# A change to a kernel

A Trainium2 kernel in Tile. Each change is traced through the code before it is run; then its result is given, and at the end why.

## The inputs

From the reference program:

~~~python
D_MODEL = 1024
BATCH = 1
SEQ = 256
DEPTH = 2
CHUNK = 64
HEAD_DIM = 128
MIX_WIDTH = D_MODEL
RET_WIDTH = MIX_WIDTH // 2
SB_WIDTH = MIX_WIDTH - RET_WIDTH
N_RET_HEADS = RET_WIDTH // HEAD_DIM
N_SB_HEADS = SB_WIDTH // HEAD_DIM
D_FF = ((8 * D_MODEL // 3 + 255) // 256) * 256
SB_BLOCK = 128
ROPE_BASE = 10000.0
EPS = 1e-6
IN_WIDTHS = (RET_WIDTH, RET_WIDTH, RET_WIDTH, RET_WIDTH, SB_WIDTH, SB_WIDTH, SB_WIDTH)
IN_WIDTH = sum(IN_WIDTHS)
IN_SPLITS = tuple(int(c) for c in np.cumsum(IN_WIDTHS)[:-1])
HEAD_DIM_2 = 64
ROPE_THETA = 10000.0
NEG_INF = -1e30
Q_BLOCK = 128
MLA_HEADS = 8
MLA_Q_RANK = 256
MLA_KV_RANK = 128
MLA_NOPE_DIM = 64
MLA_ROPE_DIM = 32
MLA_V_DIM = 64
DIL_PATTERNS = ((128, 1), (512, 4), (2048, 16))
DIL_HEADS_PER_GROUP = 4
DIL_HEADS = DIL_HEADS_PER_GROUP * len(DIL_PATTERNS)
BAND_BLOCK = 128
NA_HEADS = 8
NA_KH = 8
NA_KW = 16
GRID_W = 64
N_BRANCH = 3
D_FF_2 = -(-(8 * D_MODEL) // (3 * 256)) * 256
B_COLS = 3 * DIL_HEADS * HEAD_DIM_2
def setup_inputs(seed=0):
    out = dict(first_inputs(seed))
    for name, value in second_inputs(seed + 1).items():
        if name != "x":
            out[name + "_2"] = value
    return out
def setup_inputs(seed=0):
    import zlib
    import numpy as np
    out = dict(_drawn_inputs(seed))
    spreads = {}
    factors = {'ret_norm_g': 4.667,
     'sb_norm_g': 2.686,
     'g_mix_2': 8.0,
     'g_q_2': 8.0,
     'g_kv_2': 8.0,
     'rpb_2': 3.756,
     'g_ffn_2': 5.224,
     'g_final_2': 5.465}
    for name, (base, spread) in spreads.items():
        noise = np.random.default_rng([zlib.crc32(name.encode()), seed]).standard_normal(out[name].shape)
        drawn = base * np.exp(spread * noise) if base else spread * noise
        out[name] = __import__('jax').numpy.asarray(drawn.astype(out[name].dtype))
    for name, factor in factors.items():
        out[name] = (out[name] * factor).astype(out[name].dtype)
    return out
~~~

## The kernel

This version passes the check below. Parts that the changes do not touch are left out, as marked.

~~~python
import math
from contextlib import ExitStack
import numpy as np
import concourse.bacc as bacc
import concourse.bass as bass
import concourse.tile as tile
from concourse import mybir
from concourse.bass_utils import run_bass_kernel_spmd
F32 = mybir.dt.float32
F32R = mybir.dt.float32r
BF16 = mybir.dt.bfloat16
AF = mybir.ActivationFunctionType
# ... lines 13 to 15 left out
S = 256
D = 1024
DEPTH = 2
FF = 2816
NKT = D // 128
NFT = FF // 128
EPS = 1e-6
NEG = -1e30
CW = 1024
TOK = np.array([(p // 64) + 4 * (p % 64) for p in range(S)])
def lay_tm(w, n=512):
    k, c = w.shape
    kt = k // 128
    g = min(CW // n, kt)
    out = []
    if g == kt and CW // (n * g) > 1:
        m = CW // (n * g)
# ... lines 33 to 36 left out
    for c0 in range(0, c, n):
        for k0 in range(0, kt, g):
            a = w[k0 * 128:(k0 + g) * 128, c0:c0 + n].reshape(-1, 128, n)
            out.append(np.ascontiguousarray(a.transpose(1, 0, 2)).reshape(128, -1))
    return out
def lay_fm(w):
    return lay_tm(w, 128)
def lay_all(d):
    ch = []
    for l in range(DEPTH):
        w = d["w_in"][l]
        rq, rk, rv, rg, sq, sk, sv = (w[:, 512 * i:512 * (i + 1)] for i in range(7))
        ch += lay_tm(sv) + lay_fm(sq) + lay_fm(sk) + lay_tm(rq) + lay_tm(rk) + lay_tm(rv) + lay_tm(rg)
# ... lines 50 to 52 left out
    for l in range(DEPTH):
# ... lines 54 to 56 left out
        ch += lay_tm(qkv_b[:, :512]) + lay_fm(cq) + lay_fm(ckv)
        ch += lay_fm(np.concatenate([np.zeros((D, 64), w.dtype), kr, kr[:, 16:], kr[:, :16]], 1))
# ... lines 59 to 63 left out
        ch += lay_tm(uq, 512)
        ukv = d["w_ukv_2"][l].reshape(128, 8, 128)
        ch.append(np.concatenate([ukv[:, :, :64].reshape(128, 512), ukv[:, :, 64:].reshape(128, 512)], 1))
        ga, gb, gc = (gates[:, D * i:D * (i + 1)] for i in range(3))
        ch += lay_fm(gb) + lay_fm(qkv_c[:, :512]) + lay_fm(qkv_c[:, 512:1024]) + lay_tm(qkv_c[:, 1024:])
        ch += lay_fm(d["w_pb_2"][l]) + lay_fm(ga) + lay_fm(d["w_pa_2"][l]) + lay_fm(gc) + lay_fm(d["w_pc_2"][l])
        ch += lay_fm(d["w_o_2"][l])
        ch += lay_ffn(d["w1_2"][l], d["w3_2"][l], d["w2_2"][l])
    sizes = [c.shape[1] for c in ch]
# ... lines 73 to 80 stand in the diff
    cs = np.clip(c - 8, 0, 48)
    dr = r[None, :] - r[:, None] + 7
    dc = c[None, :] - c[:, None] + 15
    inside = (c[None, :] >= cs[:, None]) & (c[None, :] < cs[:, None] + 16)
    a = rpb[:, :, dr, np.clip(dc, 0, 30)]
    a = np.where(inside[None, None], a, np.asarray(NEG, rpb.dtype))
    return np.ascontiguousarray(a.reshape(DEPTH, 8, 2, 128, S).transpose(0, 1, 3, 2, 4))
def lay_gains(d):
    rows, at = [], {}
    for name in ("norm1_g", "norm2_g", "ret_norm_g", "sb_norm_g", "final_g", "g_mix_2", "g_q_2", "g_kv_2", "g_ffn_2", "g_final_2"):
        g = d[name].reshape(-1, 128)
        at[name] = sum(len(r) for r in rows)
        rows.append(g)
    return np.ascontiguousarray(np.concatenate(rows).T), at
# ... lines 95 to 100 left out
def constants():
# ... lines 102 to 120 left out
    cos, sin = np.concatenate([c, c], 1).T, np.concatenate([-s, s], 1).T
# ... lines 122 to 131 left out
    for d in (com, b1, b2, b3):
        at, o = {}, 0
        for k, v in d.items():
            at[k] = (o, v.shape[1])
            o += v.shape[1]
        out.append((np.ascontiguousarray(np.concatenate([v.astype(np.float32) for v in d.values()], 1)), at))
    return out
class Pair:
    def __init__(self, hi, lo):
        self.hi, self.lo = hi, lo
    def __getitem__(self, at):
# ... lines 143 to 148 stand in the diff
        self.gat = at["gains"]
        pool = lambda n, b, **k: ctx.enter_context(tc.tile_pool(name=n, bufs=b, **k))
        self.const = pool("const", 1)
        self.wp = pool("wp", 1)
        self.act = pool("act", 1)
        self.sm = pool("sm", 3)
        self.ps = pool("ps", 1, space=PSUM)
        self.k = {}
        self.next_raw = self.next_split = self.next_use = 0
        self.off = np.concatenate([[0], np.cumsum(np.array(sizes) * 128)])
        self.raw, self.pair = {}, {}
        self.left = []
        self.rope_eng = self.nc.vector
    RAW, HI, LO = 4, 6, 6
    CUT = 512
    def fetch(self, upto):
        nc = self.nc
        while self.next_raw < min(upto, len(self.sizes)):
            i = self.next_raw
            n = self.sizes[i]
            t = self.wp.tile([128, CW], F32, tag="raw", bufs=self.RAW, name="raw")
# ... lines 170 to 173 left out
    def split(self, upto):
        nc = self.nc
        while self.next_split < min(upto, len(self.sizes)):
# ... lines 177 to 180 left out
            hi = self.wp.tile([128, CW], F32R, tag="hi", bufs=self.HI, name="hi")
            lo = self.wp.tile([128, CW], F32R, tag="lo", bufs=self.LO, name="lo")
            for c in range(0, n, self.CUT):
                c = slice(c, min(n, c + self.CUT))
                nc.scalar.copy(out=hi[:, c], in_=raw[:, c])
                nc.vector.tensor_tensor(out=lo[:, c], in0=raw[:, c], in1=hi[:, c].bitcast(F32), op=ALU.subtract)
            self.pair[i] = Pair(hi, lo)
            self.next_split += 1
    def chunk(self, inner, ahead=4):
        i = self.next_use
        self.split(i + 1 + ahead)
        self.fetch(i + 4 + ahead)
        self.next_use += 1
        n = self.sizes[i]
        return self.pair.pop(i)[:, :n].rearrange("p (k n) -> p k n", n=inner)
    def mm3(self, out, l, r, start, stop):
        mm = self.nc.tensor.matmul
        mm(out, l.hi, r.hi, start=start, stop=False, skip_group_check=True)
        mm(out, l.hi, r.lo, start=False, stop=False, skip_group_check=True)
# ... lines 200 to 210 stand in the diff
            for k in range(min(g, nk - k0)):
                for i in range(2):
                    self.mm3(out[i][:, :n], xT[:, k0 + k, 128 * i:128 * (i + 1)], c[:, k, :], k0 + k == 0, k0 + k == nk - 1)
            if then and k0 == self.STATS * g:
# ... lines 215 to 243 stand in the diff
            nc.scalar.copy(out=out.hi, in_=ps)
            nc.vector.tensor_tensor(out=out.lo, in0=ps, in1=out.hi.bitcast(F32), op=ALU.subtract)
        else:
            nc.scalar.mul(out=out.hi, in_=ps, mul=scale)
# ... lines 248 to 253 stand in the diff
    def rsqrt(self, out, ssq, n):
        nc = self.nc
        w = ssq.shape[-1]
        t = self.sm.tile([128, 8], F32, tag="rs", name="rs")
        nc.vector.tensor_scalar(out=t[:, :w], in0=ssq, scalar1=1.0 / n, scalar2=EPS, op0=ALU.mult, op1=ALU.add)
        nc.gpsimd.tensor_tensor(out=out, in0=t[:, :w], in1=self.mh[:, :w], op=ALU.pow)
    def load_const(self, name, pool):
        arr = self.a[name]
        t = pool.tile([128, arr.shape[1]], F32, tag=name, name=name)
        self.nc.sync.dma_start(out=t, in_=arr)
        for k, (o, n) in self.at[name].items():
            self.k[k] = t[:, o:o + n]
    def transposes(self, src, tag):
        b = self.bank(tag).rearrange("p (k t) -> p k t", k=4)
        for k in range(4):
            self.nc.tensor.transpose(b[:, k, :], src[:, 128 * k:128 * (k + 1)], self.k["ident"])
        return b
    URGENT = 400
# ... lines 272 to 280 stand in the diff
        if n["last"]:
            self.norm_squares(n, m)
            for j in (m, m + 1):
                self.nc.scalar.mul(out=n["y"][:, j, :], in_=self.x[:, j, :], mul=n["g"][:, j:j + 1])
            return
        self.norm_pair(n, m)
        self.norm_squares(n, m)
    def norm_pair(self, n, m):
        nc = self.nc
        for j in (m, m + 1):
            x, o = self.x[:, j, :], n["T"][:, j, :]
# ... lines 292 to 295 left out
            nc.scalar.mul(out=o.hi, in_=x, mul=g)
            nc.vector.scalar_tensor_tensor(out=o.lo, in0=x, scalar=g, in1=o.hi.bitcast(F32), op0=ALU.mult, op1=ALU.subtract)
    def norm_squares(self, n, m):
        nc = self.nc
        for i, acc in enumerate(n["acc"]):
            sq = self.act.tile([128, 2, S], F32, tag="sq", bufs=2, name="sq")
            if i:
                for j in (0, 1):
                    nc.scalar.activation(out=sq[:, j, :], in_=self.x[:, m + j, :], func=AF.Square, scale=n["inner"][:, m + j:m + j + 1])
            else:
                self.squares = nc.scalar.activation(out=sq, in_=self.x[:, m:m + 2, :], func=AF.Square).ins
            s0, s1 = sq[:, 0, :], sq[:, 1, :]
# ... lines 308 to 310 left out
            if m == 0:
                nc.gpsimd.tensor_tensor(out=acc, in0=s0, in1=s1, op=ALU.add)
            else:
                for t in (s0, s1):
                    nc.gpsimd.tensor_tensor(out=acc, in0=acc, in1=t, op=ALU.add)
    def norm_sums(self, n):
        b = self.bank("pt")
        for i, acc in enumerate(n["acc"]):
            for j in range(2):
                self.mm(b[:, 2 * i + j:2 * i + j + 1], acc[:, 128 * j:128 * (j + 1)], self.k["ones"][:, 0:1], start=(i + j == 0))
        for t in n.get("rest", ()):
            for j in range(2):
                self.mm(b[:, j:j + 1], t[:, 128 * j:128 * (j + 1)], self.k["ones"][:, 0:1], start=False)
        return b
    def norm_cols(self, n):
        nc = self.nc
        b = self.norm_sums(n)
        if n["inner"] is None:
            n["rs"] = self.sm.tile([128, 2], F32, tag="rr", name="rr")
            self.rsqrt(n["rs"], b[:, 0:2], D)
            return
        r = self.sm.tile([128, 8], F32, tag="rf", name="rf")
        self.rsqrt(r[:, 0:2], b[:, 0:2], D)
        nc.gpsimd.tensor_tensor(out=r[:, 2:4], in0=r[:, 0:2], in1=r[:, 0:2], op=ALU.mult)
        nc.vector.tensor_tensor(out=r[:, 2:4], in0=b[:, 2:4], in1=r[:, 2:4], op=ALU.mult)
        self.rsqrt(r[:, 4:6], r[:, 2:4], D)
        rs = self.sm.tile([128, 2], F32, tag="rr", name="rr")
        nc.gpsimd.tensor_tensor(out=rs, in0=r[:, 4:6], in1=r[:, 0:2], op=ALU.mult)
        n["rs"], n["r"] = rs, r
    def norm_end(self, n):
# ... lines 341 to 345 left out
        R = self.act.tile([128, S], F32, tag="R", name="R")
        nc.scalar.copy(out=R, in_=rows[:, 0, :])
        for m in range(NKT):
            nc.vector.scalar_tensor_tensor(out=self.x[:, m, :], in0=self.x[:, m, :], scalar=n["inner"][:, m:m + 1], in1=rows[:, 1, :], op0=ALU.mult, op1=ALU.mult)
        return rs, R
    def add(self, b, m, n, R=None):
        nc = self.nc
        with self.tc.high_priority(offset=self.URGENT):
# ... lines 354 to 375 stand in the diff
        b = self.half("pt")
        for n, (rs, o) in enumerate(cols):
            for i in range(2):
                dg = self.act.tile([128, 128], F32, tag="diag", bufs=2, name="diag")
                nc.vector.tensor_scalar(out=dg, in0=self.k["ident"], scalar1=rs[:, o + i:o + i + 1], scalar2=None, op0=ALU.mult)
                self.mm(b[:, n, 128 * i:128 * (i + 1)], self.k["ones"], dg, start=(n + i == 0))
        return b
    def row(self, rs):
        b = self.row_bcast([(rs, 0)])
        r = self.act.tile([128, S], F32, tag="R", name="R")
        self.nc.scalar.copy(out=r, in_=b[:, 0, :])
        return r
    def ffn(self, n, nxt):
# ... lines 389 to 424 stand in the diff
        hd = 512 // nh
        v = ps.rearrange("p (h x) -> p h x", h=nh)
        bc = lambda t: t[:, hd * i:hd * (i + 1)].unsqueeze(1).to_broadcast([128, nh, hd])
        a = pool.tile([128, 512], F32, tag="p", bufs=2, name="ra")
        b = pool.tile([128, 512], F32, tag="pT", bufs=2, name="rb")
        for t, tab in ((a, cc), (b, ss)):
            nc.vector.scalar_tensor_tensor(out=t.rearrange("p (h x) -> p h x", h=nh), in0=v, scalar=rs[:, i:i + 1], in1=bc(tab), op0=ALU.mult, op1=ALU.mult)
        av, bv = (t.rearrange("p (h e d) -> p h e d", h=nh, e=2) for t in (a, b))
        self.rope_eng.tensor_tensor(out=av, in0=av, in1=bv[:, :, ::-1, :], op=ALU.add)
        return a
    def mixer1(self, l, n, nxt):
        nc = self.nc
        with self.tc.tile_pool(name="mix1", bufs=1) as pool:
            k = self.k
            xT = n["T"]
            first = self.tm(xT, NKT, then=lambda: self.norm_cols(n))
            rn, R = self.norm_end(n)
            mixT = self.pair_tile(pool, [128, NKT, S], "mixT")
# ... lines 443 to 450 left out
            def value(name, banks=None):
                t = pool.tile([128, 2, 512], F32, tag=name, name=name)
                for i, b in enumerate(banks or self.tm(xT, NKT)):
                    nc.scalar.mul(out=t[:, i, :], in_=b, mul=rn[:, i:i + 1])
                return t
            sv = value("sv", first)
            if l:
              with self.tc.issue_after(self.squares):
                self.nc.scalar.preload_act_table_set("natural_log_exp_and_others")
            sT = []
            Rb = R.unsqueeze(1).to_broadcast([128, 2, S])
# ... lines 462 to 469 stand in the diff
                c = slice(128 * h, 128 * (h + 1))
                self.mm(ov[:, 2 * e, :], w[:, 0:128], v[:, 0, c], start=(e == 0))
                self.mm(ov[:, 2 * e + 1, :], w[:, 128:256], v[:, 0, c], start=False, stop=False)
                self.mm(ov[:, 2 * e + 1, :], w[:, 256:384], v[:, 1, c], start=False)
            def heads_T(o, kt, name):
                b = self.bank("pt").rearrange("p (k t) -> p k t", k=4)
                for j in range(4):
                    nc.tensor.transpose(b[:, j, :], o[:, j, :], k["ident"])
# ... lines 478 to 481 left out
            def stick(hp):
                ov = self.bank("ov").rearrange("p (a t) -> p a t", a=4)
                for e in range(2):
                    h = 2 * hp + e
                    z = self.bank("sc")
                    zz = z[:, :384]
                    self.mm(z[:, 0:256], sk[:, h, 0:128], sq[:, h, :], stop=False)
                    self.mm(z[:, 256:384], sk[:, h, 128:256], sq[:, h, 128:256], start=False, stop=False)
                    self.mm(z[:, 0:128], self.identb, self.smaskb, start=False, stop=False)
                    self.mm(z[:, 256:384], self.identb, self.smaskb, start=False, stop=False)
                    m = pool.tile([128, 384], F32, tag="m", bufs=2, name="m")
                    na = pool.tile([128, 384], F32, tag="na", bufs=2, name="na")
                    nc.vector.tensor_scalar(out=m, in0=zz, scalar1=0.0, scalar2=None, op0=ALU.max)
                    nc.vector.scalar_tensor_tensor(out=na, in0=m, scalar=-2.0, in1=zz, op0=ALU.mult, op1=ALU.add)
                    nc.scalar.activation(out=na, in_=na, func=AF.Exp)
                    nc.scalar.activation(out=na, in_=na, func=AF.Ln, bias=k["ones"][:, 0:1])
                    mp = self.pair_tile(pool, [128, 384], "mp", bufs=2)
                    nc.vector.tensor_tensor(out=m, in0=m, in1=na, op=ALU.add)
                    nc.scalar.copy(out=mp.hi, in_=m)
                    nc.vector.tensor_tensor(out=mp.lo, in0=m, in1=mp.hi.bitcast(F32), op=ALU.subtract)
                    for t in (mp.hi, mp.lo):
                        self.mm(zz, self.tnegr, t, start=False, stop=False)
                    self.mm(z[:, 128:256], k["nones"], m[:, 256:384], start=False, stop=True)
                    w = pool.tile([128, 384], F32, tag="w", bufs=2, name="w")
                    self.last_exp = nc.scalar.activation(out=w, in_=zz, func=AF.Exp).ins
                    pv(ov, e, w, sv, h)
                q = pool.tile([128, 512], F32, tag="osq", name="osq")
                nc.scalar.activation(out=q, in_=ov.rearrange("p a t -> p (a t)"), func=AF.Square)
# ... lines 510 to 513 left out
                o = pool.tile([128, 4, 128], F32, tag="o", bufs=2, name="o")
                nc.vector.tensor_tensor(out=o, in0=ov, in1=rs.unsqueeze(2).to_broadcast([128, 4, 128]), op=ALU.mult)
# ... lines 516 to 521 left out
            for nm in ("rq", "rk"):
                t = pool.tile([128, 4, S], F32, tag=nm, name=nm)
                for i, b in enumerate(self.tm(xT, NKT)):
                    a = self.rope_tm(b, i, k["cc1"], k["ss1"], 4, pool, rn)
                    bt = self.transposes(a, "pt")
                    nc.scalar.copy(out=t[:, :, 128 * i:128 * (i + 1)], in_=bt)
# ... lines 528 to 530 left out
            def retention(hp):
                ov = self.bank("ov").rearrange("p (a t) -> p a t", a=4)
                for e in range(2):
                    h = 2 * hp + e
                    z = self.bank("sc")
                    self.mm(z[:, 0:256], rk[:, h, 0:128], rq[:, h, :])
                    self.mm(z[:, 256:384], rk[:, h, 128:256], rq[:, h, 128:256], start=False)
                    w = pool.tile([128, 384], F32, tag="w", bufs=2, name="w")
                    nc.vector.tensor_tensor(out=w, in0=z[:, :384], in1=k["dec"][:, 384 * h:384 * (h + 1)], op=ALU.mult)
                    pv(ov, e, w, rv, h)
# ... lines 541 to 543 left out
                for j in range(4):
                    nc.vector.bn_stats(out=st[:, j, :], in_=ov[:, j, :])
# ... lines 546 to 548 left out
                o = pool.tile([128, 4, 128], F32, tag="o", bufs=2, name="o")
                for j in range(4):
                    nc.vector.tensor_scalar(out=o[:, j, :], in0=ov[:, j, :], scalar1=mv[:, j, 0:1], scalar2=rs[:, j:j + 1], op0=ALU.subtract, op1=ALU.mult)
                return o
            def retention_gate(hp, o):
                gv = gt[:, :, 256 * hp:256 * (hp + 1)].rearrange("p i (h d) -> p h i d", h=2)
                ow = o.rearrange("p (h i) d -> p h i d", h=2)
                nc.vector.tensor_tensor(out=ow, in0=ow, in1=gv, op=ALU.mult)
                heads_T(o, 2 * hp, "ret_norm_g")
            os = [retention(hp) for hp in range(2)]
            gt = pool.tile([128, 2, 512], F32, tag="gt", name="gt")
            for i, b in enumerate(self.tm(xT, NKT)):
                with self.tc.issue_after(self.last_exp):
# ... lines 562 to 568 stand in the diff
                for j, b in enumerate(banks):
                    c = self.columns(4)
                    for e in range(2):
                        for kt in range(4):
                            self.mm3(b[:, e, :], c[:, e, kt, :], mixT[:, part + kt, :], part == 4 and e + kt == 0, part == 0 and kt == 3)
                    if part == 0:
                        self.add(b, 2 * j, n2)
            return n2
    def mixer2(self, l, n, nxt):
        nc = self.nc
        k = self.k
        with self.tc.tile_pool(name="mix2", bufs=1) as pool:
            xT = n["T"]
            first = self.tm(xT, NKT, then=lambda: self.norm_cols(n))
            rs, R = self.norm_end(n)
            Rb = R.unsqueeze(1).to_broadcast([128, 2, S])
            rh = self.sm.tile([128, 4], F32, tag="rh", name="rh")
            nc.gpsimd.tensor_scalar(out=rh[:, 0:2], in0=rs, scalar1=0.5, scalar2=None, op0=ALU.mult)
            nc.gpsimd.tensor_tensor(out=rh[:, 2:4], in0=rs, in1=rs, op=ALU.mult)
# ... lines 588 to 590 left out
            def qk_b(n, banks=None):
                for i, b in enumerate(banks or self.tm(xT, NKT)):
                    a = self.rope_tm(b, i, k["cc2"], k["ss2"], 8, pool, rs)
                    bt = self.transposes(a, "pt")
                    c = slice(128 * i, 128 * (i + 1))
                    nq = max(0, min(4, 6 - 4 * n))
                    if nq:
                        nc.scalar.copy(out=qd[:, 4 * n:4 * n + nq, c], in_=bt[:, :nq, :])
                    if nq < 4:
                        p0 = 4 * n + nq - 6
                        u = kdv[:, p0:p0 + 4 - nq, :, c]
                        nc.scalar.copy(out=u[0:64, :, 0, :], in_=bt[0:64, nq:, :])
                        nc.vector.tensor_copy(out=u[64:128, :, 1, :], in_=bt[64:128, nq:, :])
            qk_b(0, first)
            cq = self.fm2(xT, "sc")
            ck = self.fm2(xT, "sc")
            early = pool.tile([128, 8, S], F32, tag="mg", name="early")
            lat, sq, kr = early[:, 0:3, :], early[:, 3:6, :], early[:, 6, :]
            nc.scalar.activation(out=sq[:, 0:2, :], in_=cq, func=AF.Square)
            nc.scalar.activation(out=sq[:, 2, :], in_=ck[:, 0, :], func=AF.Square)
            for j in range(3):
                nc.scalar.mul(out=lat[:, j, :], in_=cq[:, j, :] if j < 2 else ck[:, 0, :], mul=self.gains("g_q_2", l, 2)[:, j:j + 1] if j < 2 else self.gains("g_kv_2", l, 1))
            nc.vector.tensor_tensor(out=kr, in0=ck[:, 1, :], in1=k["tabk"], op=ALU.mult)
            nc.gpsimd.tensor_tensor(out=kr, in0=kr, in1=R, op=ALU.mult)
            qk_b(1)
            st = self.bank("pt")
            for j, i in ((0, 0), (0, 1), (1, 0), (1, 1)):
                kts = (0, 1) if j == 0 else (2,)
                for m in kts:
                    self.mm(st[:, 2 * j + i:2 * j + i + 1], sq[:, m, 128 * i:128 * (i + 1)], k["ones"][:, 0:1], start=(m == 0 and i == 0), stop=m == kts[-1])
            rl = self.sm.tile([128, 4], F32, tag="rl", name="rl")
            ms = self.sm.tile([128, 4], F32, tag="ms", name="ms")
            for j, n in enumerate((256, 128)):
                c = slice(2 * j, 2 * j + 2)
                nc.vector.tensor_tensor(out=ms[:, c], in0=st[:, c], in1=rh[:, 2:4], op=ALU.mult)
                self.rsqrt(rl[:, c], ms[:, c], n)
                nc.gpsimd.tensor_tensor(out=rl[:, c], in0=rl[:, c], in1=rs, op=ALU.mult)
            qk_b(2)
            Rl = self.row_bcast([(rl, 0), (rl, 2)])
            for j in range(3):
                nc.vector.tensor_tensor(out=lat[:, j, :], in0=lat[:, j, :], in1=Rl[:, j // 2, :], op=ALU.mult)
            latT = Pair(*(pool.tile([128, 3, S], F32R, tag="lat" + t, name="lat" + t) for t in "hl"))
            nc.scalar.copy(out=latT.hi, in_=lat)
            nc.vector.tensor_tensor(out=latT.lo, in0=lat, in1=latT.hi.bitcast(F32), op=ALU.subtract)
            yT = {}
            def softmax_bank(z, scale, groups, bias=None, den=None):
# ... lines 637 to 639 left out
                p = pool.tile([128, 512], F32, tag="p", bufs=2, name="p")
# ... lines 641 to 643 left out
                else:
                    src = p
                    for e in range(n):
                        c = slice(w * e, w * (e + 1))
                        nc.vector.tensor_tensor_reduce(out=p[:, c], in0=z[:, c], in1=bias[e], op0=ALU.add, op1=ALU.max, scale=1.0, scalar=-3e38, accum_out=mx[:, e:e + 1])
                nm = self.sm.tile([128, 2], F32, tag="nm", name="nm")
                nc.vector.tensor_scalar(out=nm[:, :n], in0=mx[:, :n], scalar1=-scale, scalar2=None, op0=ALU.mult)
# ... lines 651 to 654 left out
            def p_T(p):
                b = self.transposes(p, "pt")
                t = pool.tile([128, 4, 128], F32, tag="pT", bufs=2, name="pT")
                nc.vector.tensor_copy(out=t, in_=b)
                return t
            def finish(ov, den, nh, i, name):
                rd = self.sm.tile([128, 8], F32, tag="rd", name="rd")
                nc.vector.reciprocal(out=rd[:, :nh], in_=den)
                y = pool.tile([128, 8, 64], F32, tag="y", name="y")
                nc.vector.tensor_tensor(out=y[:, :nh, :], in0=ov[:, :64 * nh].rearrange("p (h d) -> p h d", d=64), in1=rd[:, :nh].unsqueeze(2).to_broadcast([128, nh, 64]), op=ALU.mult)
                b = self.bank("pt").rearrange("p (k t) -> p k t", k=4)
                n = nh // 2
# ... lines 667 to 673 stand in the diff
                    ov = self.bank("ov")
                    den = self.sm.tile([128, 8], F32, tag="den", name="den")
                    for hp in range(4):
                        z = self.bank("sc")
                        for e in range(2):
                            h = 2 * hp + e
                            self.mm(z[:, S * e:S * (e + 1)], qT[:, qsel(h), 128 * i:128 * (i + 1)], kT[:, h, :], start=(e == 0))
                        bias = bias_of(hp, i) if bias_of else None
                        p = softmax_bank(z, scale, (0, 1), bias, [den[:, 2 * hp + e:2 * hp + e + 1] for e in range(2)])
                        t = p_T(p)
                        for e in range(2):
                            h = 2 * hp + e
                            for m in range(2):
                                self.mm(ov[:, 64 * h:64 * (h + 1)], t[:, 2 * e + m, :], v[:, m, 64 * h:64 * (h + 1)], start=(h == 0 and m == 0), stop=(m == 1))
                    finish(ov, den, 8, i, name)
            def dilated():
                for i in range(2):
                    own = slice(128 * i, 128 * (i + 1))
                    ov = self.bank("ov")
                    den = self.sm.tile([128, 8], F32, tag="den", name="den")
                    for s in range(4):
                        z = self.bank("sc")
                        self.mm(z[:, 0:256], qd[:, s // 2, own], kd[:, s, :])
                        self.mm(z[:, 256:384], qd[:, 2 + s // 2, own], kd[:, 4 + s, own], start=False)
                        self.mm(z[:, 384:512], qd[:, 4 + s // 2, own], kd[:, 8 + s, own], start=False)
                        p = softmax_bank(z, 0.125, (0,), [k["dmask"][:, 512 * i:512 * (i + 1)]], [den[:, s:s + 1]])
                        t = p_T(p)
                        for j, (m, h) in enumerate(((0, s), (1, s), (i, 4 + s), (i, 8 + s))):
                            self.mm(ov[:, 64 * s:64 * (s + 1)], t[:, j, :], vd[:, m, 64 * h:64 * (h + 1)], start=(s == 0 and j == 0), stop=(j == 3))
                    finish(ov, den[:, :4], 4, i, "b")
            bias_t = {}
            def na_bias(hp, i):
                if (hp, i) not in bias_t:
                    t = pool.tile([128, 2, S], F32, tag="bias", bufs=3, name="bias")
                    nc.sync.dma_start(out=t, in_=self.a["bias"][l, 2 * hp:2 * hp + 2, :, i, :].rearrange("h p s -> p h s"))
                    bias_t[hp, i] = t
                t = bias_t.pop((hp, i))
                return [t[:, e, :] for e in range(2)]
            def gates():
# ... lines 713 to 732 stand in the diff
                        with self.tc.high_priority(offset=self.URGENT):
                            nc.vector.tensor_tensor(out=t, in0=c, in1=t, op=ALU.add)
                            self.evac_pair(t, to[:, m:m + 2, :], scale=0.5)
            for i, b in enumerate(self.tm(xT, NKT)):
                nc.scalar.mul(out=vd[:, i, :512], in_=b, mul=rs[:, i:i + 1])
# ... lines 738 to 745 stand in the diff
            kav = ka.rearrange("p (a b) s -> p a b s", b=2)
            for e, p in ((0, slice(64, 128)), (1, slice(0, 64))):
                nc.scalar.copy(out=kav[p, :, e, :], in_=kb[p, :S].unsqueeze(1).to_broadcast([64, 4, S]))
            tq = k["tabq"].rearrange("p (a t) -> p a t", a=2)
# ... lines 750 to 756 stand in the diff
                            self.mm3(b[:, e, :], w[:, m, col], latT[:, m, :], e == 0 and m == 0, m == 1)
                    h = 4 * c + 2 * j
# ... lines 759 to 781 stand in the diff
            for i, b in enumerate(self.tm(xT, NKT)):
                nc.scalar.mul(out=vn[:, i, :], in_=b, mul=rs[:, i:i + 1])
# ... lines 784 to 794 stand in the diff
        nc = self.nc
        self.x = self.act.tile([128, NKT, S], F32, tag="x", name="x")
        nc.scalar.preload_act_table_set("natural_log_exp_and_others")
        load = lambda m: nc.sync.dma_start(out=self.x[:, m:m + 2, :], in_=self.a["x"][:, m:m + 2, :])
        load(0)
        self.gcols = self.const.tile([128, self.a["gains"].shape[1]], F32, tag="gcols", name="gcols")
        nc.sync.dma_start(out=self.gcols, in_=self.a["gains"])
        self.mh = self.const.tile([128, 8], F32, tag="mh", name="mh")
# ... lines 803 to 805 left out
        b = self.bank("ov")
        for _ in range(self.WARM):
            self.mm(b, warm[:, :128], warm)
        g2 = self.const.tile([128, NKT], F32, tag="g2", name="g2")
        nc.vector.tensor_tensor(out=g2, in0=self.gains("final_g"), in1=self.gains("g_mix_2", 0), op=ALU.mult)
# ... lines 811 to 821 left out
        with self.tc.tile_pool(name="c1", bufs=1) as pool:
            for m in range(0, NKT, 2):
# ... lines 824 to 827 left out
            for m in range(0, NKT, 2):
                self.norm_pair(n, m)
                self.split(m // 2 + 1)
            for m in range(0, NKT, 2):
# ... lines 832 to 839 left out
        with self.tc.tile_pool(name="c2", bufs=1) as pool:
# ... lines 841 to 854 left out
    def final(self, n):
# ... lines 856 to 858 left out
        R = self.row_bcast([(rs, 0)])[:, 0, :].unsqueeze(1).to_broadcast([128, 2, S])
        Rs = self.act.tile([128, S], F32, tag="R", name="R")
        nc.scalar.copy(out=Rs, in_=R[:, 0, :])
        for m in range(0, NKT, 2):
            y = n["y"][:, m:m + 2, :]
            if m == 2:
                nc.gpsimd.tensor_tensor(out=y, in0=y, in1=Rs.unsqueeze(1).to_broadcast([128, 2, S]), op=ALU.mult)
            else:
                nc.vector.tensor_tensor(out=y, in0=y, in1=R, op=ALU.mult)
            (nc.scalar if m in (2, 6) else nc.sync).dma_start(out=self.a["out"][:, m:m + 2, :], in_=y)
def arrays_of(d):
    w, sizes = lay_all(d)
    gains, gat = lay_gains(d)
    x = np.ascontiguousarray(d["x"].reshape(S, D)[TOK].T.reshape(NKT, 128, S).transpose(1, 0, 2))
    arrays = {"w": w, "x": x, "gains": gains, "bias": lay_bias(d["rpb_2"])}
    at = {"gains": gat}
# ... lines 875 to 878 left out
def build(nc, arrays, sizes, at, **kw):
    a = {n: nc.dram_tensor(n, v.shape, mybir.dt.from_np(v.dtype), kind="ExternalInput").ap() for n, v in arrays.items()}
    a["out"] = nc.dram_tensor("out", (128, NKT, S), F32, kind="ExternalOutput").ap()
# ... lines 882 to 884 left out
def unlay(got):
    out = np.empty((S, D), got.dtype)
    out[TOK] = got.transpose(1, 0, 2).reshape(D, S).T
# ... lines 888 to 890 left out
    arrays, sizes, at = arrays_of(d)
# ... lines 892 to 895 left out
~~~

## The check

Each version is built for the chip and then run in the instruction-level simulator with its race detector on. The run must end, and the outputs must be finite and agree with the reference within bounds. A version can fail by a data race, a semaphore race, a deadlock, NaN or inf, wrong values, a read of memory that it has not written, or a refusal by the build. The simulator fills memory that was never written with NaN and refuses most reads of bytes that still belong to an earlier tile. Tile gives a tile its slot at its first write; tiles of one tag take their slots in the order in which the code first writes them, while other ready work may be reordered; a deadlock over slots is found when the kernel is built. The race detector takes semaphore waits and drains, with what follows from them, as order. Queue order serves between TensorE's matmuls and transposes, except in the row-tile case below; on another engine it does not order a compute instruction's write after an earlier compute instruction's read, whatever the distance. It also counts as data races, when nothing orders them, two engines on one PSUM bank and 32-partition quadrant, reads included; two matmuls from different row tiles of one tiling mode into one bank and quadrant; and two Pool instructions in which different Q7 cores both read or both write the same 16 partitions, the cores being counted from each operand's start partition. A wait on an engine's compute instruction covers its earlier compute instructions. Most reads of SBUF or PSUM bytes last written under another tensor's name are refused, padding included.

## Change 1, to the kernel above

~~~diff
--- before.py
+++ after.py
@@ -73,8 +73,9 @@
     return np.concatenate([c.reshape(-1) for c in ch]), sizes
 def lay_ffn(wg, wu, wd):
     out = []
-    for a, b in zip(lay_fm(wg), lay_fm(wu)):
-        out += [a, b]
+    g, u = lay_fm(wg), lay_fm(wu)
+    for j in range(0, len(g), 2):
+        out += g[j:j + 2] + u[j:j + 2]
     return out + lay_fm(wd)
 def lay_bias(rpb):
     r, c = TOK // 64, TOK % 64
@@ -143,6 +144,10 @@
         return Pair(self.hi[at], self.lo[at])
     def rearrange(self, *a, **k):
         return Pair(self.hi.rearrange(*a, **k), self.lo.rearrange(*a, **k))
+class Twin(Pair):
+    def __init__(self, t):
+        super().__init__(t[:, :, 0, :], t[:, :, 1, :])
+        self.both = t
 class Net:
     def __init__(self, ctx, tc, a, sizes, at):
         self.tc, self.nc, self.a, self.sizes, self.at = tc, tc.nc, a, sizes, at
@@ -200,11 +205,14 @@
         mm(out, l.lo, r.hi, start=False, stop=stop, skip_group_check=True)
     def mm(self, out, l, r, start=True, stop=True):
         self.nc.tensor.matmul(out, l, r, start=start, stop=stop, skip_group_check=True)
-    def bank(self, tag="mm"):
-        n = {"mm": 4, "sc": 2, "pt": 1, "ov": 1}[tag]
+    def bank(self, tag):
+        n = {"sc": 2, "pt": 1, "ov": 1}[tag]
         return self.ps.tile([128, 512], F32, tag=tag, bufs=n, name=tag)
+    def banks(self):
+        return self.ps.tile([128, 2, 512], F32, tag="mm", bufs=2, name="mm")
     def tm(self, xT, nk, n=512, then=None):
-        out = [self.bank() for _ in range(2)]
+        b = self.banks()
+        out = [b[:, i, :] for i in range(2)]
         g = CW // n
         for k0 in range(0, nk, g):
             c = self.chunk(n)
@@ -215,29 +223,53 @@
                 then()
         return out
     STATS = 1
-    def fm2(self, xT, tag="mm", nk=NKT):
+    def fm2(self, xT, tag, nk=NKT):
         out = self.half(tag)
-        g = min(CW // 128, nk)
-        if CW // (128 * g) >= 2:
-            c = self.columns(g)
-            for j in range(2):
-                for k in range(nk):
-                    self.mm3(out[:, j, :], c[:, j, k, :], xT[:, k, :], j + k == 0, k == nk - 1)
-        else:
-            for j in range(2):
-                self.fm1(out[:, j, :], xT, j == 0, nk)
+        g = CW // 128
+        for j in range(2):
+            for k0 in range(0, nk, g):
+                c = self.chunk(128)
+                for k in range(min(g, nk - k0)):
+                    self.mm3(out[:, j, :], c[:, k, :], xT[:, k0 + k, :], j + k0 + k == 0, k0 + k == nk - 1)
         return out
     def columns(self, g):
         if not self.left:
             c = self.chunk(128).rearrange("p (m k) n -> p m k n", k=g)
             self.left = [c[:, m:m + 2] for m in range(0, CW // (128 * g), 2)]
         return self.left.pop(0)
-    def fm1(self, out, xT, start, nk=NKT):
+    def mmw(self, out, w, x, k, start, stop):
+        mm = self.nc.tensor.matmul
+        flat = lambda t: t.rearrange("p a t -> p (a t)")
+        mm(flat(out), w.hi, flat(x.both[:, k, :, :]), start=start, stop=False, skip_group_check=True)
+        mm(out[:, 0, :], w.lo, x.hi[:, k, :], start=False, stop=stop, skip_group_check=True)
+    def wide1(self, out, xT, nk=NKT):
         g = CW // 128
         for k0 in range(0, nk, g):
             c = self.chunk(128)
             for k in range(min(g, nk - k0)):
-                self.mm3(out, c[:, k, :], xT[:, k0 + k, :], start and k0 + k == 0, k0 + k == nk - 1)
+                self.mmw(out, c[:, k, :], xT, k0 + k, k0 + k == 0, k0 + k == nk - 1)
+    def quad(self):
+        return self.banks().rearrange("p e (a t) -> p e a t", a=2)
+    def wide2(self, xT, nk=NKT):
+        out = self.quad()
+        g = min(CW // 128, nk)
+        if CW // (128 * g) >= 2:
+            c = self.columns(g)
+            for j in range(2):
+                for k in range(nk):
+                    self.mmw(out[:, j], c[:, j, k, :], xT, k, k == 0, k == nk - 1)
+        else:
+            for j in range(2):
+                self.wide1(out[:, j], xT, nk)
+        return out
+    def second(self, b):
+        t = self.act.tile([128, 2, S], F32, tag="part", bufs=2, name="part")
+        t = t[:, :b.shape[1], :]
+        self.nc.scalar.copy(out=t, in_=b[:, :, 1, :])
+        return t
+    def whole(self, out, b):
+        self.nc.vector.tensor_tensor(out=out, in0=b[:, :, 0, :], in1=self.second(b), op=ALU.add)
+        return out
     def evac_pair(self, ps, out, scale=None):
         nc = self.nc
         if scale is None:
@@ -248,6 +280,8 @@
             nc.vector.scalar_tensor_tensor(out=out.lo, in0=ps, scalar=scale, in1=out.hi.bitcast(F32), op0=ALU.mult, op1=ALU.subtract)
     def pair_tile(self, pool, shape, name, bufs=1):
         return Pair(*(pool.tile(shape, F32R, tag=name + e, name=name + e, bufs=bufs) for e in "hl"))
+    def twin_tile(self, pool, k, name):
+        return Twin(pool.tile([128, k, 2, S], F32R, tag=name, name=name))
     def gains(self, name, l=0, n=NKT):
         o = self.gat[name] + n * l
         return self.gcols[:, o:o + n]
@@ -272,9 +306,9 @@
     def norm_start(self, g, natural=False, inner=None, last=False):
         n = {"g": g, "natural": natural, "inner": inner, "last": last}
         if last:
-            n["y"] = self.act.tile([128, NKT, S], F32, tag="xTh", name="y")
+            n["y"] = self.act.tile([128, NKT, S], F32, tag="xT", name="y")
         else:
-            n["T"] = self.pair_tile(self.act, [128, NKT, S], "xT")
+            n["T"] = self.twin_tile(self.act, NKT, "xT")
         n["acc"] = [self.act.tile([128, S], F32, tag=f"acc{j}", name="acc") for j in range(2 if inner is not None else 1)]
         return n
     def norm_part(self, n, m):
@@ -354,22 +388,30 @@
             x = self.x[:, m:m + 2, :]
             if R is not None:
                 t = self.act.tile([128, 2, S], F32, tag="sq", bufs=2, name="t")
-                nc.vector.tensor_tensor(out=t, in0=b, in1=R.unsqueeze(1).to_broadcast([128, 2, S]), op=ALU.mult)
-                b = t
-            nc.vector.tensor_tensor(out=x, in0=b, in1=x, op=ALU.add)
+                self.whole(t, b)
+                nc.vector.tensor_tensor(out=t, in0=t, in1=R.unsqueeze(1).to_broadcast([128, 2, S]), op=ALU.mult)
+                nc.vector.tensor_tensor(out=x, in0=t, in1=x, op=ALU.add)
+            elif len(b.shape) == 4:
+                t = self.second(b)
+                nc.vector.tensor_tensor(out=x, in0=b[:, :, 0, :], in1=x, op=ALU.add)
+                nc.vector.tensor_tensor(out=x, in0=t, in1=x, op=ALU.add)
+            else:
+                nc.vector.tensor_tensor(out=x, in0=b, in1=x, op=ALU.add)
             self.norm_part(n, m)
     def add_last(self, b, j, n, R):
         nc = self.nc
         x = self.x[:, j, :]
         with self.tc.high_priority(offset=self.URGENT):
-            t = self.act.tile([128, S], F32, tag="sq", bufs=2, name="t")
-            nc.vector.tensor_tensor(out=t, in0=b, in1=R, op=ALU.mult)
+            t = self.act.tile([128, 1, S], F32, tag="sq", bufs=2, name="t")
+            self.whole(t, b)
+            t = t[:, 0, :]
+            nc.vector.tensor_tensor(out=t, in0=t, in1=R, op=ALU.mult)
             nc.vector.tensor_tensor(out=x, in0=t, in1=x, op=ALU.add)
             sq = self.act.tile([128, S], F32, tag=f"sql{j}", name="sq")
             nc.scalar.activation(out=sq, in_=x, func=AF.Square)
             n.setdefault("rest", []).append(sq)
             nc.scalar.mul(out=n["y"][:, j, :], in_=x, mul=n["g"][:, j:j + 1])
-    def half(self, tag="mm"):
+    def half(self, tag):
         return self.bank(tag).rearrange("p (a t) -> p a t", a=2)
     def row_bcast(self, cols):
         nc = self.nc
@@ -389,36 +431,38 @@
         nc = self.nc
         with self.tc.tile_pool(name="ffn", bufs=1) as pool:
             xT = n["T"]
-            hT = self.pair_tile(pool, [128, NFT, S], "hT")
+            hT = self.twin_tile(pool, NFT, "hT")
             for j in range(NFT // 2):
-                G, U = self.half(), self.half()
-                for e in range(2):
-                    self.fm1(G[:, e, :], xT, e == 0)
-                    self.fm1(U[:, e, :], xT, e == 0)
-                    if j + e == 0:
-                        self.norm_cols(n)
+                G = self.wide2(xT)
+                U = self.quad()
+                self.wide1(U[:, 0], xT)
+                if j == 0:
+                    self.norm_cols(n)
+                self.wide1(U[:, 1], xT)
                 if j == 0:
                     rs, R = self.norm_end(n)
                     Rb = R.unsqueeze(1).to_broadcast([128, 2, S])
                 t = pool.tile([128, 2, S], F32, tag="t", bufs=2, name="t")
-                nc.vector.tensor_tensor(out=t, in0=G, in1=Rb, op=ALU.mult)
+                self.whole(t, G)
+                nc.vector.tensor_tensor(out=t, in0=t, in1=Rb, op=ALU.mult)
                 nc.scalar.activation(out=t, in_=t, func=AF.Silu)
                 h = pool.tile([128, 2, S], F32, tag="h2", bufs=2, name="h2")
-                nc.vector.tensor_tensor(out=h, in0=U, in1=t, op=ALU.mult)
-                o = hT[:, 2 * j:2 * j + 2, :]
-                nc.scalar.copy(out=o.hi, in_=h)
-                nc.vector.tensor_tensor(out=o.lo, in0=h, in1=o.hi.bitcast(F32), op=ALU.subtract)
+                self.whole(h, U)
+                nc.vector.tensor_tensor(out=h, in0=h, in1=t, op=ALU.mult)
+                hi, lo = (hT.both[:, 2 * j:2 * j + 2, e, :] for e in range(2))
+                nc.scalar.copy(out=hi, in_=h)
+                nc.vector.tensor_tensor(out=lo, in0=h, in1=hi.bitcast(F32), op=ALU.subtract)
             n2 = nxt()
             for m in range(0, NKT, 2):
                 if n2["last"] and m == NKT - 2:
                     break
-                self.add(self.fm2(hT, nk=NFT), m, n2, R)
+                self.add(self.wide2(hT, nk=NFT), m, n2, R)
             else:
                 return n2
-            for j in (NKT - 2, NKT - 1):
-                b = self.bank()[:, :S]
-                self.fm1(b, hT, True, NFT)
-                self.add_last(b, j, n2, R)
+            b = self.quad()
+            for j in (0, 1):
+                self.wide1(b[:, j], hT, NFT)
+                self.add_last(b[:, j:j + 1], NKT - 2 + j, n2, R)
             return n2
     def rope_tm(self, ps, i, cc, ss, nh, pool, rs):
         nc = self.nc
@@ -462,8 +506,9 @@
             for nm, sc in (("sq", 128 ** -0.5), ("sk", 1.0)):
                 t = pool.tile([128, 4, S], F32, tag=nm, name=nm)
                 for j in range(2):
-                    b = self.fm2(xT)
-                    nc.vector.scalar_tensor_tensor(out=t[:, 2 * j:2 * j + 2, :], in0=b, scalar=sc, in1=Rb, op0=ALU.mult, op1=ALU.mult)
+                    u = t[:, 2 * j:2 * j + 2, :]
+                    self.whole(u, self.wide2(xT))
+                    nc.vector.scalar_tensor_tensor(out=u, in0=u, scalar=sc, in1=Rb, op0=ALU.mult, op1=ALU.mult)
                 sT.append(t)
             sq, sk = sT
             def pv(ov, e, w, v, h):
@@ -562,7 +607,7 @@
                     nc.scalar.activation(out=gt[:, i, :], in_=b, func=AF.Silu, scale=rn[:, i:i + 1])
             for hp in range(2):
                 retention_gate(hp, os[hp])
-            banks = [self.half() for _ in range(NKT // 2)]
+            banks = [t[:, i, :].rearrange("p (a t) -> p a t", a=2) for t in [self.banks() for _ in range(NKT // 4)] for i in range(2)]
             for part in (4, 0):
                 if part == 0:
                     n2 = nxt()
@@ -667,7 +712,7 @@
                 for j in range(n):
                     nc.tensor.transpose(b[:, j, :], y[:, 2 * j:2 * j + 2, :].rearrange("p h d -> p (h d)"), k["ident"])
                 if name not in yT:
-                    yT[name] = self.pair_tile(pool, [128, 4, S], "yT")
+                    yT[name] = self.twin_tile(pool, 4, "yT")
                 self.evac_pair(b[:, :n, :], yT[name][:, :n, 128 * i:128 * (i + 1)])
             def wide(name, qT, kT, v, qsel, scale, bias_of):
                 for i in range(2):
@@ -713,20 +758,23 @@
                 out = []
                 for m in range(0, NKT, 2):
                     t = pool.tile([128, 2, S], F32, tag="th", bufs=4, name="th")
-                    nc.vector.tensor_tensor(out=t, in0=self.fm2(xT), in1=Rb, op=ALU.mult)
+                    self.whole(t, self.wide2(xT))
+                    nc.vector.tensor_tensor(out=t, in0=t, in1=Rb, op=ALU.mult)
                     nc.scalar.activation(out=t, in_=t, func=AF.Tanh, scale=0.5)
                     out.append(t)
                 return out
             mg = pool.tile([128, NKT, S], F32, tag="mg", name="mg")
             def branch(name, nk, th, to=None):
                 for m in range(0, NKT, 2):
-                    b = self.fm2(yT[name], nk=nk)
+                    b = self.wide2(yT[name], nk=nk)
                     c = mg[:, m:m + 2, :]
                     if name == "b":
-                        nc.vector.scalar_tensor_tensor(out=c, in0=th[m // 2], scalar=1.0, in1=b, op0=ALU.add, op1=ALU.mult)
+                        self.whole(c, b)
+                        nc.vector.scalar_tensor_tensor(out=c, in0=th[m // 2], scalar=1.0, in1=c, op0=ALU.add, op1=ALU.mult)
                         continue
                     t = pool.tile([128, 2, S], F32, tag="bias", bufs=3, name="mt")
-                    nc.vector.scalar_tensor_tensor(out=t, in0=th[m // 2], scalar=1.0, in1=b, op0=ALU.add, op1=ALU.mult)
+                    self.whole(t, b)
+                    nc.vector.scalar_tensor_tensor(out=t, in0=th[m // 2], scalar=1.0, in1=t, op0=ALU.add, op1=ALU.mult)
                     if to is None:
                         nc.gpsimd.tensor_tensor(out=c, in0=c, in1=t, op=ALU.add)
                     else:
@@ -738,8 +786,8 @@
             for i, b in enumerate(self.tm(xT, NKT, 256)):
                 nc.scalar.mul(out=vd[:, i, 512:], in_=b[:, :256], mul=rs[:, i:i + 1])
             dilated()
-            qa = pool.tile([128, 8, S], F32, tag="qa", name="qa")
-            ka = pool.tile([128, 8, S], F32, tag="ka", name="ka")
+            qk = pool.tile([128, 8, 2, S], F32, tag="qk", name="qk")
+            qa, ka = qk[:, :, 0, :], qk[:, :, 1, :]
             va = pool.tile([128, 2, 512], F32, tag="va", name="va")
             kb = self.bank("pt")
             self.mm(kb[:, :S], k["sel"], kr)
@@ -750,7 +798,7 @@
             for c in range(2):
                 w = self.chunk(512)
                 for j in range(2):
-                    b = self.bank().rearrange("p (a t) -> p a t", a=2)
+                    b = self.banks()[:, 0, :].rearrange("p (a t) -> p a t", a=2)
                     for e in range(2):
                         for m in range(2):
                             col = slice(128 * (2 * j + e), 128 * (2 * j + e + 1))
@@ -759,23 +807,26 @@
                     nc.vector.tensor_tensor(out=qa[:, h:h + 2, :], in0=b, in1=tq, op=ALU.mult)
             w = self.chunk(512)
             for j in range(2):
-                b = self.half()
+                b = self.banks()[:, 0, :].rearrange("p (a t) -> p a t", a=2)
                 for e in range(2):
                     self.mm3(b[:, e, :], w[:, 0, 128 * (2 * j + e):128 * (2 * j + e + 1)], latT[:, 2, :], e == 0, True)
                 for e, p in ((0, slice(0, 64)), (1, slice(64, 128))):
                     nc.scalar.copy(out=kav[p, 2 * j:2 * j + 2, e, :], in_=b[p])
+            b = self.banks()
             for i in range(2):
-                b = self.bank()
-                self.mm3(b, latT[:, 2, 128 * i:128 * (i + 1)], w[:, 1, :], True, True)
-                nc.scalar.copy(out=va[:, i, :], in_=b)
+                self.mm3(b[:, i, :], latT[:, 2, 128 * i:128 * (i + 1)], w[:, 1, :], True, True)
+                nc.scalar.copy(out=va[:, i, :], in_=b[:, i, :])
             wide("a", qa, ka, va, lambda h: h, 96 ** -0.5, None)
             thb = gates()
             qn = pool.tile([128, 4, S], F32, tag="qd", name="qn")
             vn = pool.tile([128, 2, 512], F32, tag="vd", name="vn")
             for j in range(2):
-                nc.vector.scalar_tensor_tensor(out=qn[:, 2 * j:2 * j + 2, :], in0=self.fm2(xT), scalar=0.125, in1=Rb, op0=ALU.mult, op1=ALU.mult)
+                u = qn[:, 2 * j:2 * j + 2, :]
+                self.whole(u, self.wide2(xT))
+                nc.vector.scalar_tensor_tensor(out=u, in0=u, scalar=0.125, in1=Rb, op0=ALU.mult, op1=ALU.mult)
             for j in range(2):
-                b = self.fm2(xT)
+                b = self.act.tile([128, 2, S], F32, tag="sq", bufs=2, name="kn")
+                self.whole(b, self.wide2(xT))
                 u = kdv[:, 2 * j:2 * j + 2, :, :]
                 nc.vector.tensor_tensor(out=u[0:64, :, 0, :], in0=b[0:64], in1=Rb[0:64], op=ALU.mult)
                 nc.vector.tensor_tensor(out=u[64:128, :, 1, :], in0=b[64:128], in1=Rb[64:128], op=ALU.mult)
@@ -784,11 +835,11 @@
             wide("c", qn, kd, vn, lambda h: h // 2, 1.0, na_bias)
             branch("b", 2, thb)
             branch("a", 4, gates())
-            mT = Pair(*(pool.tile([128, NKT, S], F32R, tag=t, name="mT") for t in ("qa", "ka")))
+            mT = self.twin_tile(pool, NKT, "qk")
             branch("c", 4, gates(), mT)
             n2 = nxt()
             for m in range(0, NKT, 2):
-                self.add(self.fm2(mT), m, n2)
+                self.add(self.wide2(mT), m, n2)
             return n2
     WARM = 12
     def run(self, stop=99):
~~~

### Trace

1. The hunks in order:
- `lay_ffn`: chunk order g,u,g,u becomes g,g,u,u.
- `Twin`: hi and lo become views of one tile [128,k,2,S], with `both` the tile.
- `bank`/`banks`: tag "mm" goes from 4 one-bank buffers to 2 buffers of [128,2,512].
- `tm`, `fm2`: `tm` takes one two-bank tile; `fm2` is now chunk-only.
- `mmw`, `wide1`, `quad`, `wide2`, `second`, `whole`: new, with new act tag "part" (bufs=2).
- `norm_start`: one tag "xT" replaces xTh/xTl.
- `add`, `add_last`, `ffn`: they consume 4-D PSUM views.
- `mixer1`: sq/sk and `banks` for the output.
- `mixer2`: yT, gates, branch, qk, va, qn, a "kn" tile in tag "sq", and mT in tag "qk".

2. PSUM space. mm is 2×2 banks, sc 2, pt 1, ov 1, which makes 8 of 8. A two-bank tile costs 4 KiB per partition. It fits exactly.

3. Weight order. w1 has 22 column blocks of K=1024, and each is 8×128 = 1024 columns, one chunk. For j=0, `wide2(xT)` has g=8 and CW//1024=1, so it calls `wide1` twice and takes g0,g1. `wide1(U[:,0])` and `wide1(U[:,1])` then take u0,u1. The layout emits g[0:2]+u[0:2]. The last trip, j=10, takes blocks 20 and 21. For w2, kt=22 gives chunks of 8, 8 and 6 k-tiles per block; `min(g, nk-k0)` gives 8, 8, 6, and the last pair takes blocks 6 and 7 by two `wide1` calls. The order agrees.

4. `columns` paths. nk=4: g=4, CW//512=2, so c[:,j,k,:] holds two blocks per chunk. nk=2: four blocks per chunk and `left` holds two pairs, so four calls use two chunks. `self.left` is empty after each branch. The plain `fm2` users cq and ck have nk=8, one chunk per j, as before.

5. `mmw` arithmetic. `out[:, j]` of the quad is [128,2,256], one bank. `flat` merges strides 256 and 1 into 512 columns. `x.both[:,k,:,:]` is 512 contiguous columns hi|lo, so half 0 gets hi·hi and half 1 gets hi·lo. Then lo·hi adds into half 0. Does the start flag lose anything? At k=0 the 512-wide matmul clears and overwrites the whole bank; every later one has start=False, and all its columns have their bits set, so they accumulate. Each bank has its own k==0 start, so bank 1's start does not touch bank 0. The result is the three products of `mm3`. One output is 512 fp32, exactly one bank. Half 1 never sees stop=True; the Trainium skill's PSUM page says last_mm behaves as 0x0, and `skip_group_check` is set.

6. `whole`. Does VectorE take two PSUM tensors? `second(b)` copies b[:,:,1,:] to SBUF by ScalarE, and the add has one PSUM operand and one SBUF operand. Argument order issues the copy first, and the add depends on it, so the two engines do not meet in the bank. Reading two banks in one instruction is stated as allowed by the Trainium skill's page on advanced details.

7. `add`, 4-D arm without R. `x = b0 + x` does not depend on the ScalarE copy, yet both read the same two banks. Do they collide? Both access one Tile tensor, and Tile serializes any same-bank pair of two engines, so they are ordered. Then x gets t added; x ends as x + half0 + half1. With R, (half0+half1)·R + x is right. In `mixer1` b is 3-D and takes the else arm.

8. `add_last`. b[:, j:j+1] is [128,1,2,256]; `second` cuts its tile to [128,1,256], and t is [128,1,S]. Bank 1 is written by the next `wide1` while bank 0 is read; these are different banks. Shapes agree.

9. Slots of "mm". ffn holds G and U, two tiles. Each is released by `whole`, which needs only the copy, "part", and t or h2. `norm_cols` and `norm_end` use "pt", so no third mm tile is wanted while R is pending. In `mixer1` the output holds both tiles through part 4 and part 0; `nxt()` and `norm_part` request no mm bank, and each bank has its own start at part 4. `first` holds one tile until `value` or `qk_b` reads it. "part" is released by the following DVE adds, whose inputs come from earlier code. No cycle shows.

10. Tag "sq" with "kn". kn is written by `whole` and read by two vector ops for each j; later sq tiles follow in code order. b[0:64] against Rb[0:64] begins in the same quadrant. PSUM is no longer read there.

11. Tag "qk". qa and ka are strided views; `kav` splits the head axis legally. ka's heads get partitions 64:128 from kb and 0:64 from b for e=0, and the reverse for e=1; qa gets all eight heads over two chunks. Nothing is read unwritten. mT is written in branch c, after `wide("a")` last read qk, and the slot release orders that. Both shapes are 16 KiB. The single-bank users `banks()[:, 0, :]` leave bank 1 unread.

12. Tag "xT": y is 8 KiB in a 16 KiB slot, first written after the gate and up products last read xT; bufs=1 orders it. mixT stays a plain Pair and is only used by `mm3`. `Twin` slices return Pair, which `evac_pair` and `norm_pair` need; every `mmw` caller passes an unsliced Twin (n["T"], hT, yT, mT). In ffn, `both[:, 2j:2j+2, e, :]` writes both halves before `wide2(hT)`.

13. SBUF. Growth is "part", 2×2048 = 4096 bytes. Estimate in mixer2, KiB: wp 16+24+24 = 64; act x 8, xT 16, acc 2, sq 4, part 4, R 1, diag 1, sql 2 = 38; mix2 together with `self.kd`: qd 6, kd 12, vd 6, mg 8, lat 6, p 4, pT 4, y 2, yT 8, bias 6, th 8, qk 16, va 4 = 90. That is 192, plus tables used here: cc2 and ss2 1, tabk 1, tabq 2, dmask 4, sel 0.5, giving 200.5. Common constants, small tiles and the unprinted warm tile may add a few KiB. Against about 208 it appears to fit, but the exact total cannot be formed since constants and some allocations are left out.

14. Remaining: ScalarE copies need no particular table set, since copy is in every set. GpSimd receives no new instruction and no PSUM operand. Calls of `bank()` without a tag in left-out lines cannot be checked; none remains in the printed ones.

15. Weighing: no printed line gives a race, wrong value or slot cycle. The riskiest new access is the VectorE read of b[:,:,0,:] in `add` beside the ScalarE copy, closed by Tile's same-bank serialization within one tile. The residual doubt is SBUF space for "part". The forecast is that the version passes.

Verdict before the run: it passes the check (chance of passing: 83 in 100).

### Result

The version passed the check. It also gave the right result on a Trainium2 chip.

## Why change 1 passed

A near version deadlocked:

~~~text
DeadlockException: Deadlock detected!
Tile bias_8132 (needed by I-8133, InstDMACopy from kernel.py::753) is waiting for a slot of tag 'bias' (without tag= or offset=, a tile's tag is its name) of pool 'mix2' (bufs=3); all of that tag's slots are held by bias_8060, bias_8084, bias_8108.
Tile pt_7449 (needed by I-7450, InstMatmult from kernel.py::303) is waiting for a slot of tag 'pt' (without tag= or offset=, a tile's tag is its name) of pool 'ps' (bufs=1); all of that tag's slots are held by pt_7429.
[cut]
~~~

From that version to this one:

~~~diff
--- before.py
+++ after.py
@@ -826,5 +826,5 @@
                 nc.vector.scalar_tensor_tensor(out=u, in0=u, scalar=0.125, in1=Rb, op0=ALU.mult, op1=ALU.mult)
             for j in range(2):
-                b = pool.tile([128, 2, S], F32, tag="th", bufs=4, name="kn")
+                b = self.act.tile([128, 2, S], F32, tag="sq", bufs=2, name="kn")
                 self.whole(b, self.wide2(xT))
                 u = kdv[:, 2 * j:2 * j + 2, :, :]
~~~

The place most easily broken is the kn buffer. The two kn products now come through `whole`, so each needs an SBUF tile. `thb = gates()` fills all four "th" slots, and `branch("b", 2, thb)` frees them only later. In the near version kn takes `tag="th", bufs=4`. Its first write then waits for a slot, while the `wide2` result stays in its "mm" tile. The two kn sums hold both "mm" slots. Branch b asks for its "mm" tiles later in code order, so it can never read `thb`. The cycle is closed.

The passing line `b = self.act.tile([128, 2, S], F32, tag="sq", bufs=2, name="kn")` uses slots whose earlier norm squares are done and whose next users come after kn.

The message names only "bias" and "pt", and its cut part may name "th". Both are likely downstream: wide c cannot consume its bias tiles without `kdv`. The printed yT tag has one slot, so `finish` of wide a likely holds "pt" until branch b reads yT["b"]. Branch b has to run ahead of that finish.

The deciding rule, that a slot is given at first write in code order, is the check's. The differing line pins the cause.

The trace in hindsight. The forecast was right. Steps 5 to 8 settle the arithmetic and the PSUM reads. The decisive place, kn's slot, gets one line in step 10, "later sq tiles follow in code order". That holds, but it never asks who holds "th" or when `thb` is freed.

Step 9's "No cycle shows" rests on ffn and `mixer1`. It does not walk `mixer2`, where branch b must pass the unfinished wide a with one yT slot.

Step 13 recounts to 64 + 38 + 90 = 192, plus 8.5 = 200.5 KiB. It rests partly on left-out shapes. The result settles that space doubt and the slot order. No second fault was named.

To carry over. When a PSUM result gains an SBUF staging tile, list who holds every slot of the chosen tag at its first write. Then check whether their release needs a PSUM tile that comes later in code order than the one being staged.
